# A change to a kernel

A Trainium2 kernel in raw Bass. Each change is traced through the code before it is run; then its result is given, and at the end why.

## The inputs

From the reference program:

~~~python
D_MODEL = 1024
BATCH = 1
SEQ = 1024
DEPTH = 1
DEC_BATCH = 8
DEC_SEQ = 1
PAST_LEN = 1024
PAGE_SIZE = 128
HEAD_DIM = 64
MIX_W = D_MODEL
RET_W = MIX_W // 2
ATT_W = MIX_W - RET_W
H_RET = RET_W // HEAD_DIM
H_ATT = ATT_W // HEAD_DIM
PROJ_SPLITS = [RET_W, 2 * RET_W, 3 * RET_W, 4 * RET_W, 4 * RET_W + ATT_W, 4 * RET_W + 2 * ATT_W]
N_PROJ = 4 * RET_W + 3 * ATT_W
RET_CHUNK = 128
DIL_BRANCHES = ((128, 1), (512, 4), (2048, 16))
MAX_WINDOW = 2048
N_KEYS = 128
N_EXPERTS = N_KEYS * N_KEYS
PEER_HEADS = 8
PEER_QDIM = 128
PEER_HALF = PEER_QDIM // 2
PEER_TOPK = 16
PEER_BLOCK = 128
EPS = 1e-6
F32 = jnp.float32
kernel_name = "hymba_retention_dilated_peer_step"
_drawn_inputs = setup_inputs
def setup_inputs(seed: int = 0) -> dict:
    key = jax.random.key(seed)
    ks = jax.random.split(key, 20)
    win = min(MAX_WINDOW, PAST_LEN)
    def nrm(k, shape, s):
        return jax.random.normal(k, shape, F32) * s
    return {
        "x_prompt": nrm(ks[0], (BATCH, SEQ, D_MODEL), 1.0),
        "x_sample": nrm(ks[1], (DEC_BATCH, DEC_SEQ, D_MODEL), 1.0),
        "c_prompt": nrm(ks[2], (BATCH, D_MODEL), 1.0),
        "c_sample": nrm(ks[3], (DEC_BATCH, D_MODEL), 1.0),
        "state_ret": nrm(ks[4], (DEPTH, DEC_BATCH, H_RET, HEAD_DIM, HEAD_DIM), 0.5),
        "cache_win_k": nrm(ks[5], (DEPTH, DEC_BATCH, win, H_ATT, HEAD_DIM), 1.0),
        "cache_win_v": nrm(ks[6], (DEPTH, DEC_BATCH, win, H_ATT, HEAD_DIM), 1.0),
        "w_ada": nrm(ks[7], (DEPTH, D_MODEL, 6 * D_MODEL), 0.5 * D_MODEL ** -0.5),
        "b_ada": nrm(ks[8], (DEPTH, 6 * D_MODEL), 0.02),
        "g_norm1": 1.0 + nrm(ks[9], (DEPTH, D_MODEL), 0.02),
        "w_in": nrm(ks[10], (DEPTH, D_MODEL, N_PROJ), D_MODEL ** -0.5),
        "g_qn": 1.0 + nrm(ks[11], (DEPTH, H_ATT, HEAD_DIM), 0.02),
        "g_kn": 1.0 + nrm(ks[12], (DEPTH, H_ATT, HEAD_DIM), 0.02),
        "g_ret": 1.0 + nrm(ks[13], (DEPTH, H_RET, HEAD_DIM), 0.02),
        "w_out": nrm(ks[14], (DEPTH, MIX_W, D_MODEL), MIX_W ** -0.5),
        "g_norm2": 1.0 + nrm(ks[15], (DEPTH, D_MODEL), 0.02),
        "w_pq": nrm(ks[16], (DEPTH, D_MODEL, PEER_HEADS * PEER_QDIM), D_MODEL ** -0.5),
        "sub_keys": nrm(ks[17], (DEPTH, PEER_HEADS, 2, N_KEYS, PEER_HALF), PEER_HALF ** -0.5),
        "peer_u": nrm(ks[18], (DEPTH, N_EXPERTS, D_MODEL), D_MODEL ** -0.5),
        "peer_v": nrm(ks[19], (DEPTH, N_EXPERTS, D_MODEL), PEER_HEADS ** -0.5),
    }
def setup_inputs(seed=0):
    import zlib
    import numpy as np
    out = dict(_drawn_inputs(seed))
    spreads = {}
    factors = {'g_norm1': 2.92, 'g_qn': 24.403, 'g_kn': 8.238, 'g_ret': 8.0, 'g_norm2': 22.192}
    for name, (base, spread) in spreads.items():
        noise = np.random.default_rng([zlib.crc32(name.encode()), seed]).standard_normal(out[name].shape)
        drawn = base * np.exp(spread * noise) if base else spread * noise
        out[name] = __import__('jax').numpy.asarray(drawn.astype(out[name].dtype))
    for name, factor in factors.items():
        out[name] = (out[name] * factor).astype(out[name].dtype)
    return out
~~~

## The kernel

This version passes the check below. Parts that the changes do not touch are left out, as marked.

~~~python
from contextlib import ExitStack
import numpy as np
import concourse.bass as bass
from concourse import mybir
F32 = mybir.dt.float32
U32 = mybir.dt.uint32
ALU = mybir.AluOpType
ACT = mybir.ActivationFunctionType
AX = mybir.AxisListType.X
ds = bass.ds
P = 128
D = 1024
KT = D // P
T = 1024 // P
B = 8
NC9 = B + 1
H = 8
HD = 64
HW = H * HD
G = H // 2
VA = HD + 1
SPAN = 2 * 1024 - P
NPROJ = 7
CHUNKS = NPROJ + 2
WBUF = 3
NB = 4
CK = 2
ORDER = (4, 5, 0, 1, 2, 3, 6)
EPS = 1e-6
MASKED = -1e30
LOWEST = -3e38
HP = 8
# ... lines 33 to 39 stand in the diff
NSEL = 256
ADA_COLS = 512
ADA_CHUNKS = 6 * D // ADA_COLS
def halves(keys):
    return [slice(0, 512), slice(512, keys)] if keys > 512 else [slice(0, keys)]
def build(nc, a):
    with ExitStack() as whole:
        def sem(name):
            return whole.enter_context(nc.semaphore(name))
        psA = whole.enter_context(nc.psum_tensor("pairA", [P, 1024], F32))
        psS = whole.enter_context(nc.psum_tensor("pairS", [P, 1024], F32))
        psT = whole.enter_context(nc.psum_tensor("pairT", [P, 1024], F32))
        psO = [whole.enter_context(nc.psum_tensor(f"bank{6 + i}", [P, 512], F32)) for i in range(2)]
        def keep(name, shape, dt=F32):
            return whole.enter_context(nc.sbuf_tensor("sb_" + name, shape, dt))
        ident = keep("ident", [P, P])
        tabs = keep("tabs", [P, 6, KT, NC9])
        subk = keep("subk", [P, HP, 2 * NK])
        sc_s = keep("sc_s", [HP * B, 2 * NK])
        w = [keep(f"w{i}", [P, CK, 512]) for i in range(NB)]
        x = keep("x", [P, D])
        s_w = [sem(f"weights{i}") for i in range(NB)]
        s_x = sem("x_loaded")
        early = (w, s_w, x, s_x)
        with ExitStack() as before:
            wd = [before.enter_context(nc.sbuf_tensor(f"sb_wd{i}", [P, KT, 512], F32)) for i in range(WBUF)]
            xs = before.enter_context(nc.sbuf_tensor("sb_xs", [B, D], F32))
# ... lines 67 to 69 left out
            condition(nc, a, sem, psT, psO, ident, tabs, subk, sample)
            decode(nc, a, sem, psA, psS, psT, psO, ident, tabs, subk, sc_s, sample, early)
        layer(nc, a, sem, psA, psS, psT, psO, ident, tabs, subk, sc_s, early)
def condition(nc, a, sem, psT, psO, ident, tabs, subk, sample):
    ps = [psT[:, 0:512], psT[:, 512:1024]]
    with ExitStack() as ctx:
        def sb(name, shape, dt=F32):
            return ctx.enter_context(nc.sbuf_tensor("ad_" + name, shape, dt))
# ... lines 78 to 98 left out
        def _(sp):
            sp.dma_start(cT[:], a["cT"]).then_inc(s_c, 16)
            sp.dma_start(ident[:], a["c_ident"]).then_inc(s_ident, 16)
# ... lines 102 to 124 left out
        def _(pe):
            def turn_ada(c):
                pe.wait_ge(s_arow, c + 1)
                for m in range(4):
                    col = (c * 4 + m) * NC9
                    last = pe.transpose(psO[1][:, col:col + NC9], arow[c % 2][0:NC9, m * P:(m + 1) * P],
                                        ident[0:NC9, 0:NC9])
# ... lines 132 to 146 left out
        def _(dve):
            steps = [0]
            def step(ins):
                steps[0] += 1
                ins.then_inc(s_chain, 1)
                dve.wait_ge(s_chain, steps[0])
# ... lines 153 to 157 left out
            for n, (sc, sh, gt) in enumerate(((1, 0, 2), (4, 3, 5))):
                gb = gnT[:, n, :].unsqueeze(2).to_broadcast([P, KT, NC9])
                step(dve.scalar_tensor_tensor(out=tabs[:, 3 * n, :, :], in0=sec[sc], scalar=1.0, in1=gb,
# ... lines 161 to 164 left out
def decode(nc, a, sem, psA, psT2, psT, psO, ident, tabs, subk, sc_s, sample, early):
    psS = [psA, psT2]
    ps = [psT[:, 0:512], psT[:, 512:1024]]
    BH = B * H
# ... lines 169 to 172 left out
    with ExitStack() as ctx:
        def sb(name, shape, dt=F32):
            return ctx.enter_context(nc.sbuf_tensor("de_" + name, shape, dt))
        w, s_w, xs, s_xs = sample
        xns = sb("xns", [B, D])
        h2s = sb("h2s", [B, D])
        junk = h2s
        rows = sb("rows", [NC9, 3, D])
        gts = sb("gts", [B, D])
# ... lines 182 to 185 left out
        mixs = sb("mixs", [B, D])
# ... lines 187 to 205 left out
        part = sb("part", [BH, HD])
        srg = sb("srg", [BH, HD])
        mix = sb("mix", [BH, 2, HD])
        S = sb("S", [BH, NSEL + 1])
# ... lines 210 to 287 left out
        def _(pool):
# ... lines 289 to 307 left out
            pool.dma_start(a["h2"][0:3, :].rearrange("(o r) n -> o r n", o=1), rows[B:NC9, :, :]).then_inc(s_st, 16)
            pool.wait_ge(s_h2, 2)
            pool.dma_start(a["x_mid"][T * P:T * P + B, :], xms[:]).then_inc(s_st, 16)
            pool.dma_start(a["h2"][T * P:T * P + B, :], h2s[:]).then_inc(s_st, 16)
# ... lines 312 to 356 left out
        def _(pe):
            pe.wait_ge(s_xn, 1)
            for k in range(KT):
                last = pe.transpose(psO[0][:, k * B:(k + 1) * B], xns[:, k * P:(k + 1) * P], ident[0:B, 0:B])
# ... lines 361 to 370 left out
            for n, sec_no in enumerate((2, 3, 4, 5)):
                if n >= 2:
                    pe.wait_ge(s_rowc, n - 1)
                for k in range(KT):
                    last = pe.transpose(psS[n % 2][0:NC9, k * P:(k + 1) * P], tabs[:, sec_no, k, :], ident[:])
                last.then_inc(s_rows, 1)
            pe.wait_ge(s_aq, 1)
            pe.transpose(psO[0][:, 0:BH], aq2[:].rearrange("p e d -> p (e d)"), ident[0:BH, 0:BH]).then_inc(s_aT, 1)
# ... lines 379 to 388 left out
            for j in range(2):
                last = pe.transpose(psO[0][:, j * BH:(j + 1) * BH], S[:, j * P:(j + 1) * P], ident[0:BH, 0:BH])
# ... lines 391 to 401 left out
            for k in range(KT):
                last = pe.transpose(psO[1][:, k * B:(k + 1) * B], mixs[:, k * P:(k + 1) * P], ident[0:B, 0:B])
# ... lines 404 to 414 left out
            for k in range(KT):
                last = pe.transpose(psO[1][:, k * B:(k + 1) * B], h2s[:, k * P:(k + 1) * P], ident[0:B, 0:B])
            last.then_inc(s_sp, 1)
            pe.wait_ge(s_sa, 1)
            for half in range(2):
                c = CHUNKS + half
                pe.wait_ge(s_w[c % WBUF], 16 * (c // WBUF + 1))
                for k in range(KT):
                    last = pe.matmul(psS[1][0:B, half * 512:half * 512 + 512], h2sT[:, k, :], w[c % WBUF][:, k, :],
# ... lines 424 to 426 left out
            for h in range(HP):
                last = pe.transpose(psO[1][:, h * B:(h + 1) * B], q_s[:, h * P:(h + 1) * P], ident[0:B, 0:B])
# ... lines 429 to 435 left out
        def _(dve):
            steps = [0]
            def step(ins):
                steps[0] += 1
                ins.then_inc(s_ch, 1)
                dve.wait_ge(s_ch, steps[0])
            def norm(src, n):
                step(dve.tensor_tensor_reduce(junk[:], src[:], src[:], 1.0, 0.0, ALU.mult, ALU.add, stB[:, 0:1]))
                dve.tensor_scalar(stB[:, 1:2], stB[:, 0:1], 1.0 / D, EPS, ALU.mult, ALU.add).then_inc(s_var, 1)
# ... lines 445 to 519 left out
def layer(nc, a, sem, psA, psS, psT, psO, ident, tabs, subk, sc_s, early):
    GROUPS = TOPK // GRP
    STEPS = HP * GROUPS
    N = T * HP
# ... lines 524 to 562 left out
    with ExitStack() as ctx:
        def sb(name, shape, dt=F32):
            return ctx.enter_context(nc.sbuf_tensor("pr_" + name, shape, dt))
# ... lines 566 to 570 left out
        h2b = kTva[:, 0:B * D].rearrange("p (b d) -> p b d", b=B)
        dist = sb("dist", [P, 1024])
        count = sb("count", [P, 1024])
        mask = sb("mask", [P, P])
        gk = sb("gk", [P, HW])
        wend = sb("wend", [P, H])
        qst = sb("qst", [P, H])
        cdecay = sb("cdecay", [P, G])
        qkscale = sb("qkscale", [P, 2 * H])
        gqT = sb("gqT", [P, G])
        gretT = sb("gretT", [P, KT])
        hT = sb("hT", [P, KT, P])
        qk = sb("qk", [P, 2 * HW])
        rows4 = sb("rows4", [P, 4, HW])
        gt1row = rows4[:, 0:2, :].rearrange("p a c -> p (a c)")
        b2row = rows4[:, 2:4, :].rearrange("p a c -> p (a c)")
        turned = sb("turned", [P, 3, G, P])
        rqT, kwT, aqT = (turned[:, i] for i in range(3))
        mixT = turned[:, 0:2].rearrange("p a g i -> p (a g) i")
        state = sb("state", [P, G, P])
        sp = [sb(f"sp{i}", [P, 1024]) for i in range(2)]
        pt = sb("pt", [P, 1024])
        st = sb("st", [P, 64])
        ss, var, std, rstd = (st[:, i:i + 1] for i in range(4))
        ssx, varx, stdx, rstdx = ([st[:, 4 + 4 * u + i:5 + 4 * u + i] for u in range(2)] for i in range(4))
        nmax = st[:, 16:24]
        rden = st[:, 24:32]
        mu = st[:, 32:40]
# ... lines 599 to 605 stand in the diff
        sc = sb("sc", [P, 2 * NK])
        work = sb("work", [P, 256])
        cand = sb("cand", [P, TOPK, TOPK])
        hit = cand
        top = sb("top", [P, 3, TOPK])
        pos = sb("pos", [P, 3, TOPK], U32)
        half_pos = sb("half_pos", [P, 2, TOPK], U32)
        half_f = sb("half_f", [P, 2, TOPK])
# ... lines 614 to 620 stand in the diff
        dot = sb("dot", [P, TOPK])
        act_h = sb("act_h", [P, TOPK])
        expert_s = sb("expert_s", [ROWS_S, TOPK])
        delta_s = sb("delta_s", [ROWS_S, TOPK])
# ... lines 625 to 633 stand in the diff
        hTB = sp[0][:].rearrange("p (k i) -> p k i", k=KT)
        def x_of(t):
            return pt if t in SECOND else x
        def hT_of(t):
            return hTB if t in SECOND else hT[:]
        def qk_of(t):
            return raw[:, 0:2, :].rearrange("p a c -> p (a c)") if t in SECOND else qk[:]
        def rows_of(t):
            return raw[:, 2:6, :] if t in SECOND else rows4[:]
        s_const = sem("layer_const_loaded")
        s_init = sem("layer_buffers_set")
        s_rows = sem("rows_loaded")
        s_varx = sem("x_variance")
        s_stdx = sem("x_deviation")
        s_var = sem("variance")
        s_std = sem("deviation")
        s_xT = sem("x_turned")
        s_xTA = sem("x_turned_read")
        s_wu = sem("weights_used")
        s_pjB = sem("second_projected")
        s_evB = sem("second_projection_read")
        s_av = sem("values_staged")
        s_rk = sem("second_retention_rows_weighed")
        s_xn = sem("x_normed")
        s_T = sem("turned_in_psum")
        s_TA = sem("turned_read_act")
        s_TD = sem("turned_read_dve")
        s_pj = sem("projected")
        s_evA = sem("projection_read_act")
        s_evD = sem("projection_read_dve")
        s_qkn = sem("qk_normed")
        s_rs = sem("ret_scores")
        s_sT = sem("ret_scores_masked")
        s_state = sem("ret_state")
        s_S = sem("att_scores")
        s_nm = sem("att_max")
        s_P = sem("att_probs")
        s_PT = sem("att_probs_weighted")
        s_pv = sem("att_output")
        s_gated = sem("ret_gated")
        s_mix = sem("mixed")
        s_xm = sem("x_mid_chunk")
        s_h2 = sem("h2_ready")
        s_q = sem("queries_copied")
        s_owk = sem("stored_wk")
        s_owv = sem("stored_wv")
        s_oxm = sem("stored_x_mid")
        s_oret = sem("stored_state")
        s_ch = sem("dve_step")
        s_sc = sem("peer_scores")
# ... lines 684 to 690 stand in the diff
        s_gelu = sem("gelu")
        s_coef = sem("expert_weights")
        s_dg = sem("values_weighted")
        s_free = sem("ring_free")
        s_y = sem("peer_summed")
        s_yT = sem("peer_sum_copied")
        s_yb = sem("peer_sum_turned_back")
        s_out = sem("y_ready")
        s_xmid = sem("x_mid_loaded")
        s_st = sem("y_stored")
        s_tops = sem("sample_experts_chosen")
        s_ges = sem("sample_gates_exp")
        s_gts = sem("sample_gates")
        s_xs = sem("sample_experts_stored")
        s_xl = sem("sample_experts_loaded")
        s_sxT = sem("sample_experts_placed")
        s_ws = sem("sample_inputs_loaded")
        s_h2b = sem("sample_h2_spread")
        s_dgs = sem("sample_weights_placed")
        s_ysum = sem("sample_summed")
        s_ys = sem("y_sample_stored")
        w_in = a["w_in"].rearrange("(k p) n -> p k n", p=P)
        w_out = a["w_out"].rearrange("(k p) n -> p k n", p=P)
        w_pq = a["w_pq"].rearrange("(k p) n -> p k n", p=P)
        consts = [(wend, a["c_wend"]), (cdecay, a["c_cdecay"]), (qkscale, a["c_qkscale"]), (iota, a["c_iota"]),
                  (gk, a["g_qk"][:, HW:2 * HW]), (mask, a["c_intra"][:, 0:P]),
                  (dist, a["c_dist"][:, 0:1024]), (count, a["c_count"][:, 0:1024])]
# ... lines 718 to 723 left out
        def _(spq):
# ... lines 725 to 743 left out
            def load_rows(t):
                if own(t):
                    spq.wait_ge(s_gated, t + 1)
                    spq.dma_start(gt1row, a["h2"][0:1, :].to_broadcast([P, D])).then_inc(s_rows, 16)
                    spq.dma_start(b2row, a["h2"][2:3, :].to_broadcast([P, D])).then_inc(s_rows, 16)
                spq.wait_ge(s_pv, t * H + H)
                spq.dma_start(sp[0][:], a["x_all"][t * P:(t + 1) * P, :]).then_inc(s_rows, 16)
                spq.dma_start(pt[:], a["h2"][1:2, :].to_broadcast([P, D])).then_inc(s_rows, 16)
# ... lines 752 to 806 left out
            ret = a["ret_prompt"].rearrange("(g e d) f -> e d g f", e=2, d=HD)
            for e in range(2):
                spq.dma_start(ret[e], state[e * HD:(e + 1) * HD, :, e * HD:(e + 1) * HD]).then_inc(s_oret, 16)
            store_y(T - 2)
            load_mid(T - 1)
            spq.wait_ge(s_q, 2 * T)
            spq.wait_ge(s_TA, 5 * T)
            spq.wait_ge(s_owv, 16 * T)
            spq.dma_start(gt2s, a["gt2_sample"]).then_inc(s_ws, 16)
            spq.dma_start(xmid_s, a["x_mid"][T * P:T * P + B, :]).then_inc(s_ws, 16)
            for b in range(B):
                row = a["h2"][T * P + b:T * P + b + 1, :].to_broadcast([P, D])
                spq.dma_start(h2b[:, b, :], row).then_inc(s_h2b, 16)
            for n, (src, name) in enumerate(((expert_s, "expert_s"), (gate_s, "gate_s"))):
                spq.wait_ge(s_gts, n + 1)
                spq.dma_start(a[name].rearrange("h b k -> (h b) k"), src[:]).then_inc(s_xs, 16)
            spq.wait_ge(s_xs, 32)
            for dst, name in ((expT_f, "expert_s"), (gateT, "gate_s")):
                for h in range(HP):
                    spq.dma_start(dst[h * TOPK:(h + 1) * TOPK, :], a[name][h].rearrange("b k -> k b"),
                                  allow_slow_non_contiguous=True).then_inc(s_xl, 16)
            store_y(T - 1)
            spq.wait_ge(s_out, T + 1)
            spq.dma_start(a["y_sample"], y_s).then_inc(s_ys, 16)
            spq.wait_ge(s_owk, 16 * T)
            spq.wait_ge(s_oret, 32)
            spq.wait_ge(s_ys, 16)
# ... lines 834 to 857 stand in the diff
                for t in range(T):
                    if own(t):
                        tiles = (t, t + 1) if t in FIRST else (t,)
                        yield when(t, 0)
                        for v in tiles:
                            act.wait_ge(s_varx, v + 1)
                            act.activation(stdx[v - t], varx[v - t], ACT.Sqrt).then_inc(s_stdx, 1)
                        for v in tiles:
                            yield when(t, 3 + 2 * (v - t))
                            act.wait_ge(s_xT, v + 1)
                            for k in range(KT):
                                last = act.activation(hT_of(v)[:, k, :], psT[:, k * P:(k + 1) * P], ACT.Identity,
                                                      scale=tabs[:, 0, k, B:B + 1], bias=tabs[:, 1, k, B:B + 1])
                            last.then_inc(s_xTA, 1)
                    def queries(t):
                        act.wait_ge(s_T, 14 * t + 14)
                        act.activation(qT[:].rearrange("p h i -> p (h i)"), psT[:], ACT.Copy).then_inc(s_TA, 1)
                    def second(i):
                        if t in FIRST:
                            p = FIRST[t]
                            act.wait_ge(s_pjB, NPROJ * p + i + 1)
                            if i == 1:
                                act.wait_ge(s_owk, 16 * t)
                            if i < 6:
                                act.activation(raw[:, i, :], psO[1][:], ACT.Silu if i == 5 else ACT.Copy).then_inc(s_evB, 1)
                            else:
                                act.activation(staged[:, 1, :], psO[1][:], ACT.Copy).then_inc(s_av, 1)
                                act.activation(va[:, t + 1, :].rearrange("p (h e) -> p h e", e=VA)[:, :, 0:HD],
                                               psO[1][:].rearrange("p (h d) -> p h d", d=HD), ACT.Copy).then_inc(s_evB, 1)
                    def turned_aqk():
# ... lines 888 to 891 left out
                        for g in range(G):
                            act.activation(aqT[:, g, :], psT[:, g * P:(g + 1) * P], ACT.Identity, scale=gqT[:, g:g + 1])
# ... lines 894 to 954 left out
                    for k in range(KT):
                        last = act.activation(mixT[:, k, :], psT[:, k * P:(k + 1) * P], ACT.Identity,
# ... lines 957 to 972 left out
            def scores_out(n):
                act.wait_ge(s_sc, n + 1)
                if n >= 1:
                    act.wait_ge(s_scu, n)
                act.activation(sc[:], psO[0][:, 0:2 * NK], ACT.Copy).then_inc(s_scc, 1)
            pace = Pace(front())
            pace.upto(-1)
            def gates(n):
                act.wait_ge(s_top, n + 1)
                act.activation(gate_h[n % 2][:], delta[n % 2][:], ACT.Exp,
                               accum_out=gsum[n % 2][:, 0:1]).then_inc(s_ge, 1)
            for n in range(AHEAD):
                scores_out(n)
                if n == 1:
                    gates(0)
            for n in range(N):
                u = n % 2
                act.wait_ge(s_gn, n + 1)
                for q in range(GROUPS):
                    j = n * GROUPS + q
                    act.wait_ge(s_dot, j + 1)
                    c = slice(q * GRP, q * GRP + GRP)
                    act.activation(act_h[:, c], dot[:, c], ACT.Gelu).then_inc(s_gelu, 1)
                    act.wait_ge(s_gelu, j + 1)
                    for s in range(q * GRP, q * GRP + GRP):
                        last = act.activation(act_h[:, s:s + 1], act_h[:, s:s + 1], ACT.Identity, scale=gate_h[u][:, s:s + 1])
# ... lines 999 to 1005 stand in the diff
                        gates(n + 1)
                    if q == 2 and n == N - 1:
                        act.wait_ge(s_tops, 1)
                        act.activation(gate_s[:], delta_s[:], ACT.Exp, accum_out=gsum_s[:, 0:1]).then_inc(s_ges, 1)
                    if q == 7 and n + AHEAD < N:
                        scores_out(n + AHEAD)
                    pace.upto(j)
            for b in range(B):
                act.wait_ge(s_dot, N * GROUPS + b + 1)
                act.activation(act_h[:, b:b + 1], dot[:, b:b + 1], ACT.Gelu).then_inc(s_gelu, 1)
        @block.tensor
        def _(pe):
            def product(t, n, q, lhs, out):
                i = CHUNK0[t] + 4 * n + q
                pe.wait_ge(s_w[i % NB], 16 * (i // NB + 1))
                for j in range(CK):
                    k = q * CK + j
                    last = pe.matmul(out, lhs[:, k, :], w[i % NB][:, j, :], start=(k == 0), stop=(k == KT - 1))
                return last
            def alone(t, n, q, lhs, bank):
                last = product(t, n, q, lhs, psS[:, bank * 512:bank * 512 + 512])
                last.then_inc(s_wu, 1)
                if q == 3:
                    pe.wait_ge(s_wu, CHUNK0[t] + 4 * n + 4)
                    pe.sem_inc(s_pj, 1)
            def across(t, m, k, lhs):
# ... lines 1032 to 1041 left out
            def turn(src, at, n):
                for k in range(n):
                    last = pe.transpose(psT[:, at + k * P:at + (k + 1) * P], src[:, k * P:(k + 1) * P], ident[:])
                return last
            def front():
                for t in range(T):
# ... lines 1048 to 1184 left out
                    turn(h2[t % 2], 0, KT).then_inc(s_T, 1)
                    for k in range(KT):
                        yield mark(t, 34 + k // 2)
                        if k == 0:
                            pe.wait_ge(s_TA, 5 * t + 4)
                            pe.wait_ge(s_xm, 2 * t + 2)
                        across(t, 1, k, hT)
                    if t not in SECOND or t == T - 1:
                        yield mark_queries(t)
                        turn_queries(t)
            def peer_scores(n):
                pe.wait_ge(s_TA, 5 * (n // HP) + 5)
                if n >= 1:
                    pe.wait_ge(s_scc, n)
                pe.matmul(psO[0][:, 0:2 * NK], qT[:, n % HP, :], subk[:, n % HP, :],
                          start=True, stop=True).then_inc(s_sc, 1)
            pace = Pace(front())
            pace.upto(-1)
            for n in range(AHEAD):
                peer_scores(n)
            for n in range(N):
                t, h = n // HP, n % HP
                for q in range(GROUPS):
                    if q == 0 and h == 0 and t >= 1:
                        pe.wait_ge(s_yT, t)
                        for k in range(KT):
                            last = pe.transpose(psA[:, k * P:(k + 1) * P], yT[:, k, :], ident[:])
                        last.then_inc(s_yb, 1)
                        pe.wait_ge(s_out, t)
                    pe.wait_ge(s_dg, n * GROUPS + q + 1)
# ... lines 1215 to 1221 stand in the diff
                    if q == 5 and n + AHEAD < N:
                        peer_scores(n + AHEAD)
                    pace.upto(n * GROUPS + q)
            pe.wait_ge(s_yT, T)
            for k in range(KT):
# ... lines 1227 to 1236 stand in the diff
        def _(dve):
            steps = [0]
            def step(ins):
                steps[0] += 1
                ins.then_inc(s_ch, 1)
                dve.wait_ge(s_ch, steps[0])
            def restart():
                dve.sem_clear(s_ch)
                steps[0] = 0
            def heads(ap):
                return ap.rearrange("p (h d) -> p h d", d=HD)
            def front():
                for t in range(T):
                    keys = keys_of(t)
                    rows = rows_of(t)
                    rqw, kw, srg = rows[:, 0, :], rows[:, 1, :], rows[:, 3, :]
                    osb = rqw
                    qkt = qk_of(t)
                    def squares_qk():
                        step(dve.tensor_tensor(pt[:], qkt, qkt, ALU.mult))
                        step(dve.tensor_reduce(ssq, heads(pt[:]), AX, ALU.add))
                        dve.tensor_scalar(varq, ssq, 1.0 / HD, EPS, ALU.mult, ALU.add).then_inc(s_var, 1)
                    def weigh_rows(dst, src, by):
                        return dve.tensor_tensor(heads(dst), heads(src), by[:].unsqueeze(2).to_broadcast([P, H, HD]), ALU.mult)
                    def norm_qk():
                        dve.wait_ge(s_std, 3 * t + 1)
                        step(dve.reciprocal(rstdq, stdq))
# ... lines 1264 to 1266 left out
                        dve.tensor_tensor(qkt[:, HW:2 * HW], qkt[:, HW:2 * HW], gk[:], ALU.mult).then_inc(s_qkn, 1)
                    if own(t):
                        tiles = (t, t + 1) if t in FIRST else (t,)
                        yield when(t, 0)
                        for v in tiles:
# ... lines 1272 to 1274 left out
                            dve.tensor_scalar(varx[v - t], ssx[v - t], 1.0 / D, EPS, ALU.mult, ALU.add).then_inc(s_varx, 1)
# ... lines 1276 to 1407 left out
                    dve.tensor_scalar(var, ss, 1.0 / D, EPS, ALU.mult, ALU.add).then_inc(s_var, 1)
# ... lines 1409 to 1411 left out
                    step(dve.scalar_tensor_tensor(out=h2[t % 2][:], in0=qk[:], scalar=rstd, in1=pt[:],
                                                  op0=ALU.mult, op1=ALU.mult))
                    dve.tensor_tensor(h2[t % 2][:], h2[t % 2][:], b2row, ALU.add).then_inc(s_h2, 1)
# ... lines 1415 to 1421 left out
            def choose(part, r, scores, delta, expert_f):
                if part in (1, 2):
                    c = part - 1
                    best8(r, top[0:r, c, :], pos[0:r, c, :], scores[:, c * NK:(c + 1) * NK], NK)
                    next8(r, top[0:r, c, :], pos[0:r, c, :], NK)
                if part == 3:
                    step(dve.tensor_tensor(cand[0:r], top[0:r, 0, :].unsqueeze(2).to_broadcast([r, TOPK, TOPK]),
                                           top[0:r, 1, :].unsqueeze(1).to_broadcast([r, TOPK, TOPK]), ALU.add))
                    best8(r, top[0:r, 2, :], pos[0:r, 2, :], cand[0:r].rearrange("p a b -> p (a b)"), TOPK * TOPK)
                if part == 4:
                    next8(r, top[0:r, 2, :], pos[0:r, 2, :], TOPK * TOPK)
                    step(dve.tensor_scalar(half_pos[0:r, 0, :], pos[0:r, 2, :], 4, None, ALU.logical_shift_right))
                    step(dve.tensor_scalar(half_pos[0:r, 1, :], pos[0:r, 2, :], TOPK - 1, None, ALU.bitwise_and))
                    step(dve.tensor_copy(half_f[0:r], half_pos[0:r]))
                    step(dve.tensor_copy(key_f[0:r], pos[0:r, 0:2, :]))
                if part in (5, 6):
                    c = part - 5
                    step(dve.tensor_tensor(hit[0:r], half_f[0:r, c, :].unsqueeze(2).to_broadcast([r, TOPK, TOPK]),
                                           iota[0:r].unsqueeze(1).to_broadcast([r, TOPK, TOPK]), ALU.is_equal))
                    step(dve.tensor_tensor(hit[0:r], hit[0:r],
                                           key_f[0:r, c, :].unsqueeze(1).to_broadcast([r, TOPK, TOPK]), ALU.mult))
                    step(dve.tensor_reduce(pick[0:r, c, :], hit[0:r], AX, ALU.add))
                if part == 7:
                    step(dve.tensor_scalar(delta[:], top[0:r, 2, :], top[0:r, 2, 0:1], None, ALU.subtract))
                    step(dve.scalar_tensor_tensor(out=expert_f[:], in0=pick[0:r, 0, :], scalar=float(NK),
                                                  in1=pick[0:r, 1, :], op0=ALU.mult, op1=ALU.add))
            def choose_next(part, n):
# ... lines 1449 to 1459 stand in the diff
                step(dve.reciprocal(gsum[u][:, 1:2], gsum[u][:, 0:1]))
                dve.tensor_scalar(gate_h[u][:], gate_h[u][:], gsum[u][:, 1:2], None, ALU.mult).then_inc(s_gn, 1)
            PARTS = 8
# ... lines 1463 to 1471 stand in the diff
            for n in range(N):
                t, h, u = n // HP, n % HP, n % 2
# ... lines 1474 to 1482 stand in the diff
                        dve.wait_ge(s_free, n * TOPK)
                        if t + 1 < T and own(t + 1):
                            dve.wait_ge(s_T, 14 * (t + 1) + 1)
                            dve.wait_ge(s_owk, 16 * (t + 2))
                        else:
# ... lines 1488 to 1493 stand in the diff
                        dve.wait_ge(s_xmid, 16 * t)
                        dve.wait_ge(s_yb, t)
# ... lines 1496 to 1501 stand in the diff
                            dve.sem_inc(s_tops, 1)
                            dve.sem_inc(s_gts, 1)
                    if n == N - 1 and q == 4:
                        dve.wait_ge(s_ges, 1)
                        step(dve.reciprocal(gsum_s[:, 1:2], gsum_s[:, 0:1]))
                        dve.tensor_scalar(gate_s[:], gate_s[:], gsum_s[:, 1:2], None, ALU.mult).then_inc(s_gts, 1)
                    pace.upto(n * GROUPS + q)
            restart()
            dve.wait_ge(s_free, N * TOPK)
            dve.tensor_tensor(yT, psA[:].rearrange("p (k i) -> p k i", k=KT),
                              tabs[:, 5, :, B:B + 1].to_broadcast([P, KT, P]), ALU.mult).then_inc(s_yT, 1)
            dve.wait_ge(s_xmid, 16 * T)
            dve.wait_ge(s_yb, T)
# ... lines 1515 to 1524 stand in the diff
                if b >= 1:
                    c = b - 1
                    dve.wait_ge(s_gelu, N * GROUPS + c + 1)
                    dve.tensor_scalar(coef[:, c, c:c + 1], act_h[:, c:c + 1], gateT[:, c:c + 1], None, ALU.mult)\
                       .then_inc(s_dgs, 1)
            dve.wait_ge(s_ws, 32)
            dve.wait_ge(s_ysum, 1)
            step(dve.tensor_tensor(y_s, psS[0:B, :], gt2s, ALU.mult))
            dve.tensor_tensor(y_s, y_s, xmid_s, ALU.add).then_inc(s_out, 1)
def _constants():
    f = np.float64
    c = {"c_ident": np.eye(P)}
    c["c_iota"] = np.tile(np.arange(TOPK, dtype=f), (P, 1))
    def counts(d):
        inside = [(d >= 0) & (d <= window) & (d % dil == 0) for window, dil in BRANCHES]
        return np.sum(inside, axis=0).astype(f)
    p, col = np.arange(P)[:, None], np.arange(SPAN)[None, :]
    d = p + (T - 1) * P - col
    c["c_dist"] = np.where(counts(d) > 0, -d, MASKED)
    d = (T - 1 - col // P) * P + col % P - p
    c["c_count"] = counts(d)
    log_decay = np.log1p(-np.exp2(-5.0 - np.arange(H, dtype=f)))
    i = np.arange(P)
    diff = i[None, :] - i[:, None]
    c["c_intra"] = np.concatenate([np.where(diff >= 0, np.exp(np.maximum(diff, 0) * g), 0) * HD ** -0.5
                                   for g in np.concatenate([log_decay[0::2], log_decay[1::2]])], axis=1)
    pair = np.exp((i + 1)[None, None, :] * log_decay.reshape(G, 2, 1))
    c["c_wstart"] = np.repeat(pair.transpose(1, 0, 2), HD, axis=0).reshape(P, G * P)
    c["c_wend"] = np.exp((P - 1 - i)[:, None] * log_decay[None, :]) * HD ** -0.5
    c["c_cdecay"] = np.repeat(np.exp(P * log_decay).reshape(G, 2).T, HD, axis=0)
# ... lines 1555 to 1566 left out
def _layout(x):
    z = {k: np.asarray(v) for k, v in x.items()}
    r = {"x_sample": z["x_sample"][:, 0]}
    r["x_all"] = np.concatenate([z["x_prompt"][0], np.zeros((P, D), np.float32)])
    c = np.concatenate([z["c_sample"], z["c_prompt"]], axis=0).T
# ... lines 1572 to 1575 left out
    r["gnT"] = np.stack([z["g_norm1"][0].reshape(KT, P).T, z["g_norm2"][0].reshape(KT, P).T], axis=1)
# ... lines 1577 to 1581 left out
    r["uv"] = np.concatenate([z["peer_u"][0], z["peer_v"][0]], axis=1)
# ... lines 1583 to 1588 left out
    r["g_qk_s"] = np.tile(np.stack([z["g_qn"][0], z["g_kn"][0]], axis=1), (B, 1, 1))
# ... lines 1590 to 1592 left out
_OUTS = {"y_prompt": (1024, D), "y_sample": (B, D), "ret_prompt": (H * HD, HD), "wk_prompt": (1024, HW),
         "wv_prompt": (1024, HW), "ret_sample": (B * H, HD * HD), "wk_sample": (B * H, HD), "wv_sample": (B * H, HD)}
_SCRATCH = {"x_mid": ((T + 1) * P, D), "h2": ((T + 1) * P, D), "gt2_sample": (B, D),
            "expert_s": (HP, B, TOPK), "gate_s": (HP, B, TOPK), "proj_s": (NPROJ, B, HW), "mix_s": (B * H, 2 * HD)}
def kernel(**inputs):
# ... lines 1598 to 1611 left out
    return (got["y_prompt"].reshape(1, 1024, D), got["y_sample"].reshape(B, 1, D),
# ... lines 1613 to 1615 left out
~~~

## The check

Each version is built for the chip and then run in the instruction-level simulator with its race detector on. The run must end, and the outputs must be finite and agree with the reference within bounds. A version can fail by a data race, a semaphore race, a deadlock, NaN or inf, wrong values, a read of memory that it has not written, or a refusal by the build. The simulator fills memory that was never written with NaN and refuses most reads of bytes that still belong to an earlier tile.

## Change 1, to the kernel above

~~~diff
--- before.py
+++ after.py
@@ -33,7 +33,8 @@
 TOPK = 16
 NK = 128
 SLOTS = HP * TOPK
-RING = 8
+RING_U = 6
+RING_V = 10
 GRP = 2
 PAST = 1024
 BRANCHES = ((128, 1), (512, 4), (2048, 16))
@@ -599,7 +600,8 @@
         st16 = sb("st16", [P, 4, 16])
         ssq, varq, stdq, rstdq = (st16[:, i, :] for i in range(4))
         iota = sb("iota", [P, TOPK])
-        ring = [sb(f"ring{i}", [P, 2 * D]) for i in range(RING)]
+        ring_u = [sb(f"ring_u{i}", [P, D]) for i in range(RING_U)]
+        ring_v = [sb(f"ring_v{i}", [P, D]) for i in range(RING_V)]
         h2 = [sb(f"h2_{i}", [P, D]) for i in range(2)]
         xmid = sb("xmid", [P, D])
         qT = sb("qT", [P, HP, P])
@@ -614,7 +616,8 @@
         key_f = sb("key_f", [P, 2, TOPK])
         pick = sb("pick", [P, 2, TOPK])
         expert_f = sb("expert_f", [P, TOPK])
-        expert = [sb(f"expert{u}", [P, TOPK], U32) for u in range(2)]
+        expert_u = [sb(f"expert_u{u}", [P, TOPK], U32) for u in range(2)]
+        expert_v = [sb(f"expert_v{u}", [P, TOPK], U32) for u in range(2)]
         delta = [sb(f"delta{u}", [P, TOPK]) for u in range(2)]
         gate_h = [sb(f"gate_h{u}", [P, TOPK]) for u in range(2)]
         gsum = [sb(f"gsum{u}", [P, 2]) for u in range(2)]
@@ -625,9 +628,10 @@
         gate_s = sb("gate_s", [ROWS_S, TOPK])
         gsum_s = sb("gsum_s", [ROWS_S, 2])
         expT_f = sb("expT_f", [P, B])
-        expT = sb("expT", [P, B], U32)
+        expT_u = sb("expT_u", [P, B], U32)
+        expT_v = sb("expT_v", [P, B], U32)
         gateT = sb("gateT", [P, B])
-        coef = sb("coef", [P, B, B])
+        coef = gk[:, 0:B * B].rearrange("p (b c) -> p b c", b=B)
         gt2s, xmid_s, y_s = x[0:B, :], sp[0][0:B, :], sp[1][0:B, :]
         yT = qk[:].rearrange("p (k i) -> p k i", k=KT)
         staged = sp[1][:].rearrange("p (u c) -> p u c", u=2)
@@ -684,7 +688,8 @@
         s_scc = sem("peer_scores_copied")
         s_scu = sem("peer_scores_used")
         s_top = sem("experts_chosen")
-        s_g = [sem(f"gathered{i}") for i in range(RING)]
+        s_gu = [sem(f"gathered_u{i}") for i in range(RING_U)]
+        s_gv = [sem(f"gathered_v{i}") for i in range(RING_V)]
         s_ge = sem("gates_exp")
         s_gn = sem("gates_normalised")
         s_dot = sem("dots")
@@ -834,24 +839,38 @@
             spq.wait_ge(s_st, 16 * T)
         @block.gpsimd
         def _(pool):
-            def gather(r, index):
-                pool.indirect_dma_start(ring[r][:], None, a["uv"],
-                                        bass.IndirectOffsetOnAxis(ap=index, axis=0)).then_inc(s_g[r], 16)
+            rows_uv = a["uv"].rearrange("e (c d) -> (e c) d", c=2)
+            def gather_u(i, index):
+                pool.indirect_dma_start(ring_u[i % RING_U][:], None, rows_uv,
+                                        bass.IndirectOffsetOnAxis(ap=index, axis=0)).then_inc(s_gu[i % RING_U], 16)
+            def gather_v(i, index):
+                pool.indirect_dma_start(ring_v[i % RING_V][:], None, rows_uv,
+                                        bass.IndirectOffsetOnAxis(ap=index, axis=0)).then_inc(s_gv[i % RING_V], 16)
             pool.memset(va, 1.0).then_inc(s_init, 1)
             pool.memset(state[:], 0.0).then_inc(s_init, 1)
             pool.memset(gretT[:], 1.0).then_inc(s_init, 1)
+            def dots_before(i):
+                return (i // GRP + 1) if i < N * TOPK else N * GROUPS + (i - N * TOPK) + 1
             for n in range(N):
                 pool.wait_ge(s_top, n + 1)
                 for s in range(TOPK):
-                    if n * TOPK + s >= RING:
-                        pool.wait_ge(s_free, n * TOPK + s - RING + 1)
-                    gather(s % RING, expert[n % 2][:, s:s + 1])
+                    i = n * TOPK + s
+                    if i >= RING_U:
+                        pool.wait_ge(s_dot, dots_before(i - RING_U))
+                    gather_u(i, expert_u[n % 2][:, s:s + 1])
+                    if i >= RING_V:
+                        pool.wait_ge(s_free, i - RING_V + 1)
+                    gather_v(i, expert_v[n % 2][:, s:s + 1])
             pool.wait_ge(s_xl, 32 * HP)
-            pool.tensor_copy(expT[:], expT_f[:]).then_inc(s_sxT, 1)
-            pool.wait_ge(s_sxT, 1)
+            pool.tensor_scalar(expT_u[:], expT_f[:], 2.0, None, ALU.mult).then_inc(s_sxT, 1)
+            pool.tensor_scalar(expT_v[:], expT_f[:], 2.0, 1.0, ALU.mult, ALU.add).then_inc(s_sxT, 1)
+            pool.wait_ge(s_sxT, 2)
             for b in range(B):
-                pool.wait_ge(s_free, N * TOPK - RING + b + 1)
-                gather(b, expT[:, b:b + 1])
+                i = N * TOPK + b
+                pool.wait_ge(s_dot, dots_before(i - RING_U))
+                gather_u(i, expT_u[:, b:b + 1])
+                pool.wait_ge(s_free, i - RING_V + 1)
+                gather_v(i, expT_v[:, b:b + 1])
         @block.scalar
         def _(act):
             def front():
@@ -999,7 +1018,9 @@
                     last.then_inc(s_coef, 1)
                     act.wait_ge(s_coef, j + 1)
                     for s in range(q * GRP, q * GRP + GRP):
-                        last = act.activation(ring[s % RING][:, D:2 * D], ring[s % RING][:, D:2 * D], ACT.Identity,
+                        i = n * TOPK + s
+                        act.wait_ge(s_gv[i % RING_V], 16 * (i // RING_V + 1))
+                        last = act.activation(ring_v[i % RING_V][:], ring_v[i % RING_V][:], ACT.Identity,
                                               scale=act_h[:, s:s + 1])
                     last.then_inc(s_dg, 1)
                     if q == 2 and n + 1 < N:
@@ -1215,7 +1236,7 @@
                     for s in range(q * GRP, q * GRP + GRP):
                         for k in range(KT):
                             last = pe.matmul(psA[:, k * P:(k + 1) * P],
-                                             ring[s % RING][:, D + k * P:D + (k + 1) * P], ident[:],
+                                             ring_v[(n * TOPK + s) % RING_V][:, k * P:(k + 1) * P], ident[:],
                                              start=(h == 0 and s == 0 and k % 4 == 0), stop=False, is_transpose=True,
                                              skip_group_check=True)
                         last.then_inc(s_free, 1)
@@ -1227,10 +1248,12 @@
                 last = pe.transpose(psA[:, k * P:(k + 1) * P], yT[:, k, :], ident[:])
             last.then_inc(s_yb, 1)
             for b in range(B):
+                i = N * TOPK + b
                 pe.wait_ge(s_dgs, b + 1)
+                pe.wait_ge(s_gv[i % RING_V], 16 * (i // RING_V + 1))
                 for half in range(2):
                     last = pe.matmul(psS[0:B, half * 512:half * 512 + 512], coef[:, b, :],
-                                     ring[b][:, D + half * 512:D + half * 512 + 512],
+                                     ring_v[i % RING_V][:, half * 512:half * 512 + 512],
                                      start=(b == 0), stop=(b == B - 1), skip_group_check=True)
             last.then_inc(s_ysum, 1)
         @block.vector
@@ -1449,11 +1472,15 @@
                 u = n % 2
                 if part == 1:
                     dve.wait_ge(s_scc, n + 1)
-                choose(part, P, sc, delta[u], expert_f)
+                if part < 8:
+                    choose(part, P, sc, delta[u], expert_f)
                 if part == 2:
                     dve.sem_inc(s_scu, 1)
-                if part == 7:
-                    dve.tensor_copy(expert[u][:], expert_f[:]).then_inc(s_top, 1)
+                if part == 8:
+                    step(dve.tensor_scalar(pick[:, 0, :], expert_f[:], 2.0, None, ALU.mult))
+                    step(dve.tensor_scalar(pick[:, 1, :], expert_f[:], 2.0, 1.0, ALU.mult, ALU.add))
+                    step(dve.tensor_copy(expert_u[u][:], pick[:, 0, :]))
+                    dve.tensor_copy(expert_v[u][:], pick[:, 1, :]).then_inc(s_top, 1)
             def gates(n):
                 u = n % 2
                 dve.wait_ge(s_ge, n + 1)
@@ -1463,9 +1490,8 @@
             assert PARTS == GROUPS
             pace = Pace(front())
             pace.upto(-1)
-            step(dve.memset(coef[:], 0.0))
             for n in range(2):
-                for part in range(PARTS):
+                for part in range(PARTS + 1):
                     choose_next(part, n)
                 if n == 0:
                     gates(0)
@@ -1474,9 +1500,10 @@
                 restart()
                 for q in range(GROUPS):
                     for s in range(q * GRP, q * GRP + GRP):
-                        r = s % RING
-                        dve.wait_ge(s_g[r], (n * (TOPK // RING) + s // RING) * 16 + 16)
-                        last = dve.tensor_tensor_reduce(ring[r][:, 0:D], ring[r][:, 0:D], h2[t % 2][:], 1.0, 0.0,
+                        i = n * TOPK + s
+                        r = i % RING_U
+                        dve.wait_ge(s_gu[r], 16 * (i // RING_U + 1))
+                        last = dve.tensor_tensor_reduce(ring_u[r][:], ring_u[r][:], h2[t % 2][:], 1.0, 0.0,
                                                         ALU.mult, ALU.add, dot[:, s:s + 1])
                     last.then_inc(s_dot, 1)
                     if q == 0 and h == 0 and t >= 1:
@@ -1488,6 +1515,9 @@
                             dve.wait_ge(s_oxm, 16 * (t + 1))
                         dve.tensor_tensor(yT, psA[:].rearrange("p (k i) -> p k i", k=KT),
                                           tabs[:, 5, :, B:B + 1].to_broadcast([P, KT, P]), ALU.mult).then_inc(s_yT, 1)
+                    if q == 1 and n >= 1 and n + 1 < N:
+                        dve.wait_ge(s_dg, n * GROUPS)
+                        choose_next(8, n + 1)
                     if n + 2 < N:
                         choose_next(q, n + 2)
                     if q == 0 and h == 0 and t >= 1:
@@ -1496,6 +1526,8 @@
                         dve.tensor_tensor(xmid[:], psA[:], xmid[:], ALU.add).then_inc(s_out, 1)
                     if q == 4 and n + 1 < N:
                         gates(n + 1)
+                    if n == N - 2 and q == 0:
+                        step(dve.memset(coef, 0.0))
                     if n == N - 2:
                         choose(q, ROWS_S, sc_s, delta_s, expert_s)
                         if q == GROUPS - 1:
@@ -1515,10 +1547,12 @@
             dve.tensor_tensor(xmid[:], psA[:], xmid[:], ALU.add).then_inc(s_out, 1)
             for b in range(B + 1):
                 if b < B:
-                    dve.wait_ge(s_g[b], N * (TOPK // RING) * 16 + 16)
+                    i = N * TOPK + b
+                    r = i % RING_U
+                    dve.wait_ge(s_gu[r], 16 * (i // RING_U + 1))
                     if b == 0:
                         dve.wait_ge(s_h2b, 16 * B)
-                    dve.tensor_tensor_reduce(ring[b][:, 0:D], ring[b][:, 0:D], h2b[:, b, :], 1.0, 0.0,
+                    dve.tensor_tensor_reduce(ring_u[r][:], ring_u[r][:], h2b[:, b, :], 1.0, 0.0,
                                              ALU.mult, ALU.add, dot[:, b:b + 1]).then_inc(s_dot, 1)
                 if b == 0:
                     dve.wait_ge(s_xl, 32 * HP)
~~~

### Trace

Step 1. Hunks in order.
- Constants: `RING = 8` becomes `RING_U = 6`, `RING_V = 10`.
- Tiles: `ring` [P, 2D] splits into `ring_u` and `ring_v` [P, D]. `expert` and `expT` split into _u and _v pairs. `coef` becomes a view of `gk`.
- Semaphores: `s_g` (8) becomes `s_gu` (6) and `s_gv` (10).
- Pool: two gathers per item from `rows_uv`, waiting on `s_dot` and `s_free`. The sample indices come from two `tensor_scalar`.
- ACT: waits on `s_gv`, scales `ring_v`.
- PE: reads `ring_v`; the sample part waits on `s_gv`.
- DVE: a part 8 that writes the indices and raises `s_top`; it runs in the prologue and at q == 1. Dots wait on `s_gu`. The memset of `coef` moves to n = N-2, q = 0.

Step 2. Space and semaphores. The old rings take 8 × 8192 = 65536 bytes per partition, the new ones 16 × 4096 = 65536. The extra `expert` pair adds 128 bytes, the extra `expT` 32, and `coef` gives back 256. Eight semaphores are added; the layer lists about 84 including the rings, of the 256 on the core, of which some are reserved. The sums in the other two functions are left out, but eight more is small.

Step 3. Row view. `a["uv"]` is 16384 rows of 2048, u first (`np.concatenate([peer_u, peer_v], axis=1)`). `"e (c d) -> (e c) d"` with c=2 gives 32768 rows of 1024; row 2e is u and 2e+1 is v. Part 8 computes 2e and 2e+1 in fp32, at most 32767, which is below 2^24 and exact. The fp32-to-U32 copy has the same form as the old one.

Step 4. `ring_u` reuse. Item i waits `dots_before(i - 6)`. For i=6 this is s_dot >= 1, raised by the dot of item 1, which follows item 0 on the strict FIFO Vector queue. For i=7 it is (1//2)+1 = 1, the same increment, on item 1 itself. For i=500: 494//2+1 = 248, group 247 holding items 494 and 495. In the sample with N=64: i=1024 gives 1018//2+1 = 510; i=1029 gives 1023//2+1 = 512; i=1030 gives 512+0+1 = 513, the first sample dot. Each value names the right reader. The wait `16 * (i // RING_U + 1)` counts one gather per slot in flight, since i+6 is issued only after the dot of i, which waited for the full count.

Step 5. `ring_v` reuse. Item i waits `s_free >= i - 9`, so items 0..i-10 were read by PE. Only item i-10 held the slot. ACT waits `16 * (i // RING_V + 1)`: item 9 wants 16 on slot 9, item 10 wants 32 on slot 0, item 1023 wants 16*103 on slot 3. PE reads after `s_dg`, raised by ACT after scaling the pair. The last sample gather, i=1031, waits 1022 of 1024 frees. Sample items use eight different slots of ten and PE waits for each.

Step 6. `dot` has 16 columns; does the looser u wait let DVE overwrite a column ACT has not read? Pool is sequential: before `gather_u(i)` it waited for `gather_v(i-1)`, s_free >= i-10, so item i-11 is through ACT and PE. ACT's Gelu on item i-16 lies further back. The chain PE, Pool, gather, `s_gu`, DVE carries that order.

Step 7. Index buffers. Part 8 for n+1 at iteration n, q = 1, overwrites the buffers of n-1. `dve.wait_ge(s_dg, n * GROUPS)` means ACT finished every pair of n-1, each after its `s_gv`, so all v gathers landed; DVE itself waited `s_gu` for the u gathers. At n=1 it waits 8 and writes buffer 0. In the prologue, buffers 0 and 1 are fresh.

Step 8. Does `expert_f` survive? Part 7 for n+2 writes it at iteration n, q = 7. Next comes `choose_next(0, n+3)`, where part 0 matches no branch, then part 8 at iteration n+1, q = 1, ahead of `choose_next(1, ...)`. At n = N-2 the sample selection writes `expert_s`. `pick` is scratch: part 8 writes it at q=1, parts 5 and 6 refill it, part 7 reads it. The three writes that feed later reads go through `step`, so the same-engine read-after-write hazard is closed.

Step 9. `s_top` count. The prologue gives 2 and iterations 1..N-2 give N-2, so N in all. Pool at n wants n+1; ACT `gates(n+1)` at q == 2 of n wants n+2, raised by DVE at q = 1 of n. `delta` was written with a step in part 7. Its overwrite for n+2 follows `gates(n)` on DVE, which waited `s_ge`. `restart()` clears `s_ch` with no step pending, because every step waits.

Step 10. Could the new wait close a cycle? DVE at (n, 1) waits for ACT group 8n-1. That needs v(16n-1), issued after u(16n-1), which wants the dot of item 16n-7 (done), and after s_free of items up to 16n-11, all within n-1. At a tile boundary PE waits `s_yT` and `s_out`, but only in iteration n, and DVE raises both during q=0, before this wait. ACT's front work up to slot 8n-2 faces DVE front work already passed, as DVE ran `pace.upto(8n)`. For a general slot j, ACT needs PE only through item 2j-9, where the old ring needed 2j-7, so the coupling is looser. `gates(n+1)` at q=4 needs ACT through group q=2: v(16n+5), u(16n+5) after the dot of 16n-1. The waits only point backward.

Step 11. `coef` on `gk`. The 8 × 8 view covers columns 0..63. The printed reader of `gk` is `norm_qk` on DVE. Tile 7's h2 feeds dots from n=56, so that reader ran before the memset at n=62. The memset is stepped, and the diagonal writes come after the loop. The front lines left out at 1264-1266 and 1276-1407 could hold another reader, yet the front for tile 7 must end before its experts are chosen. DVE writes one cell of row c, and PE reads row b after `s_dgs`.

Step 12. Pool operands. `tensor_scalar` reads SBUF fp32 and writes SBUF U32, no PSUM. Both raise `s_sxT` and Pool waits 2 before any gather, which covers the hazard between Q7 cores. The Trainium skill's GPSIMD page names no limit against this form, and does not list it explicitly either; the values are exact integers.

Step 13. Names. No printed changed line uses `ring`, `expert[` or `s_g[` afterwards; the new local `i` does not disturb `product` or `second`, which bind their own.

Step 14. Weighing. No fault was found. The riskiest new access is the overwrite of `expert_u`/`expert_v` while gathers may still read them; `dve.wait_ge(s_dg, n * GROUPS)` together with DVE's own `s_gu` waits closes it. Remaining doubt rests on the Pool `tensor_scalar` with a U32 output and on front lines left out. The forecast is a pass.

Verdict before the run: it passes the check (chance of passing: 85 in 100).

### Result

The version passed the check. It also gave the right result on a Trainium2 chip.

## Why change 1 passed

A near version failed with a data race:

~~~text
RaceCondition: Single-core race (core 0)
WRITE(pr_expert_v0) without proper synchronization with prior op READ(pr_expert_v0) that updates gathered_v5 to 32, but this WRITE only waited on gathered_v5 >= 16.
Prior Instruction I-1666 :  PL DMACopy out=[dt.float32@pr_ring_v5_set:[[1024, 128], [1, 1024]]] in=[dt.float32@uv_set:[[1024, 32768], [1, 1024]], dt.uint32@pr_expert_v0_set+15:[[16, 128], [1, 1]], R[Pool_last_index_1664]] queue=qPoolDynamic mode=Copy oob_is_err=True cce_op=AluOpType.bypass single_packet=False ant_dge_precooked=False  update:S[gathered_v5]+=16
[cut]
~~~

From that version to this one:

~~~diff
--- before.py
+++ after.py
@@ -1473,8 +1473,9 @@
                 if part == 1:
                     dve.wait_ge(s_scc, n + 1)
-                choose(part, P, sc, delta[u], expert_f)
+                if part < 8:
+                    choose(part, P, sc, delta[u], expert_f)
                 if part == 2:
                     dve.sem_inc(s_scu, 1)
-                if part == 7:
+                if part == 8:
                     step(dve.tensor_scalar(pick[:, 0, :], expert_f[:], 2.0, None, ALU.mult))
                     step(dve.tensor_scalar(pick[:, 1, :], expert_f[:], 2.0, 1.0, ALU.mult, ALU.add))
@@ -1491,5 +1492,5 @@
             pace.upto(-1)
             for n in range(2):
-                for part in range(PARTS):
+                for part in range(PARTS + 1):
                     choose_next(part, n)
                 if n == 0:
@@ -1515,4 +1516,7 @@
                         dve.tensor_tensor(yT, psA[:].rearrange("p (k i) -> p k i", k=KT),
                                           tabs[:, 5, :, B:B + 1].to_broadcast([P, KT, P]), ALU.mult).then_inc(s_yT, 1)
+                    if q == 1 and n >= 1 and n + 1 < N:
+                        dve.wait_ge(s_dg, n * GROUPS)
+                        choose_next(8, n + 1)
                     if n + 2 < N:
                         choose_next(q, n + 2)
~~~

The fragile place is the overwrite of the index buffers. `expert_v[u]` holds the offsets that `gather_v` reads, and Vector rewrites the same buffer two heads later. Vector's own waits are on `s_gu`, and they do not cover a v gather that Pool issues after the last u gather waited for. Pool issues `gather_v` after `gather_u` for the same item, so a landed u row says nothing about the v gather.

The near version wrote the indices in part 7, which runs at `q == 7` of iteration n for head n+2. At n = 0 that rewrites `expert_v0`. The message names a gather that reads `pr_expert_v0_set+15` into `ring_v5`. This is item 15, since 15 % 10 = 5, and its completion brings `gathered_v5` to 32. The write had waited only for 16, which is item 5.

Here the writes are part 8, run at `q == 1` of the next iteration behind `dve.wait_ge(s_dg, n * GROUPS)`. At n = 1 that wants 8, the last pair of head 0. ACT raises it only after `act.wait_ge(s_gv[i % RING_V], 16 * (i // RING_V + 1))`, which for item 15 is 32. The deciding rule comes from the message: a write to the offsets must follow the full completion count of the gather that reads them. The DMA page agrees that only the full count means the transfer has finished.

The trace in hindsight. The forecast was right. Step 7 decided it: `s_dg >= n * GROUPS` covers the v gathers of head n-1 and Vector's `s_gu` waits cover the u gathers. Steps 8 and 9 support the delay: `expert_f` survives until part 8, and `s_top` reaches N = 64. The recounts hold, among them 84 layer semaphores, `s_dot` values 510, 512 and 513, and 1022 of 1024 frees. Step 11 left a possible `gk` reader in unseen front lines, and step 12 left the Pool `tensor_scalar` with U32 output open. The simulator run shows no race on `gk`, and the right result on the chip settles the Pool form for these inputs.

To carry over. When one gather is split into two streams that each read their own index buffer, check that every overwrite of each index buffer waits, directly or through another engine, on the completion of that buffer's own gathers, not only on gathers of the other stream that Pool issued before them.
